# A change to a kernel

A Trainium2 kernel in raw Bass for eight cores. Each change is traced through the code before it is run; then its result is given, and at the end why.

## The reference

~~~python
import jax, jax.numpy as jnp
from jax import lax
import numpy as np
D_MODEL = 1024
BATCH = 8
SEQ = 8192
DEPTH = 1
EPS = 1e-6
D_FF = 2816
A_WIDTH = 1024
A_GROUPS = 8
A_GROUP_DIM = A_WIDTH // A_GROUPS
A_CHUNK = 128
B_HEADS = 4
B_KEY_DIM = D_MODEL // 2
B_VAL_DIM = D_MODEL
B_HEAD_K = B_KEY_DIM // B_HEADS
B_HEAD_V = B_VAL_DIM // B_HEADS
B_GATE_RANK = 16
B_GATE_TAU = 16.0
B_CHUNK = 64
IN_SIZES = (A_WIDTH, A_WIDTH,
            B_KEY_DIM, B_KEY_DIM,
            B_VAL_DIM, B_VAL_DIM,
            B_GATE_RANK,
            2 * D_MODEL)
D_IN = sum(IN_SIZES)
kernel_name = "hybrid_gmlp_gla_macaron_block"
def _rmsnorm(x, g):
    xf = x.astype(jnp.float32)
    y = xf * lax.rsqrt(jnp.mean(xf * xf, axis=-1, keepdims=True) + EPS)
    return (y * g.astype(jnp.float32)).astype(x.dtype)
def _layernorm(x, g, b):
    xf = x.astype(jnp.float32)
    mu = jnp.mean(xf, axis=-1, keepdims=True)
    var = jnp.mean(jnp.square(xf - mu), axis=-1, keepdims=True)
    y = (xf - mu) * lax.rsqrt(var + EPS)
    return (y * g.astype(jnp.float32) + b.astype(jnp.float32)).astype(x.dtype)
def _swiglu(x, w_in, w_out):
    a, b = jnp.split(x @ w_in, 2, axis=-1)
    return (jax.nn.silu(a) * b) @ w_out
def _split(z, sizes):
    idx = [int(i) for i in np.cumsum(sizes)[:-1]]
    return jnp.split(z, idx, axis=-1)
def _gmlp_mixer(u, v, ln_g, ln_b, w_s, b_s):
    bsz, s, _ = u.shape
    u = jax.nn.gelu(u, approximate=False)
    v = _layernorm(jax.nn.gelu(v, approximate=False), ln_g, ln_b)
    v = v.reshape(bsz, s // A_CHUNK, A_CHUNK, A_GROUPS, A_GROUP_DIM)
    mask = jnp.tril(jnp.ones((A_CHUNK, A_CHUNK), dtype=bool))
    ws = jnp.where(mask[None], w_s, jnp.zeros_like(w_s))
    sp = jnp.einsum('gij,bnjgc->bnigc', ws, v) + b_s.T[None, None, :, :, None]
    return u * sp.reshape(bsz, s, A_WIDTH)
def _gla_mixer(q, k, v, r, a_lr, w_alpha, b_alpha, head_g):
    bsz, s, _ = q.shape
    n = s // B_CHUNK
    f32 = jnp.float32
    log_a = jax.nn.log_sigmoid((a_lr @ w_alpha + b_alpha).astype(f32)) / B_GATE_TAU
    def heads(t, d):
        return t.astype(f32).reshape(bsz, n, B_CHUNK, B_HEADS, d).transpose(0, 3, 1, 2, 4)
    qh = heads(q, B_HEAD_K) * (B_HEAD_K ** -0.5)
    kh = heads(k, B_HEAD_K)
    vh = heads(v, B_HEAD_V)
    bcum = jnp.cumsum(heads(log_a, B_HEAD_K), axis=3)
    b_mid = bcum[:, :, :, B_CHUNK // 2 - 1:B_CHUNK // 2, :]
    b_last = bcum[:, :, :, -1, :]
    q_in = qh * jnp.exp(bcum - b_mid)
    k_in = kh * jnp.exp(b_mid - bcum)
    scores = jnp.einsum('bhnik,bhnjk->bhnij', q_in, k_in)
    cmask = jnp.tril(jnp.ones((B_CHUNK, B_CHUNK), dtype=bool))
    scores = jnp.where(cmask, scores, 0.0)
    o_intra = jnp.einsum('bhnij,bhnjv->bhniv', scores, vh)
    q_out = qh * jnp.exp(bcum)
    k_st = kh * jnp.exp(b_last[:, :, :, None, :] - bcum)
    decay = jnp.exp(b_last)
    def step(state, xs):
        qn, kn, vn, dn = xs
        o = jnp.einsum('bhik,bhkv->bhiv', qn, state)
        state = dn[..., None] * state + jnp.einsum('bhjk,bhjv->bhkv', kn, vn)
        return state, o
    s0 = jnp.zeros((bsz, B_HEADS, B_HEAD_K, B_HEAD_V), f32)
    xs = (jnp.moveaxis(q_out, 2, 0), jnp.moveaxis(k_st, 2, 0),
          jnp.moveaxis(vh, 2, 0), jnp.moveaxis(decay, 2, 0))
    _, o_inter = lax.scan(step, s0, xs)
    o = o_intra + jnp.moveaxis(o_inter, 0, 2)
    o = o.transpose(0, 2, 3, 1, 4).reshape(bsz, s, B_HEADS, B_HEAD_V)
    o = o * lax.rsqrt(jnp.mean(o * o, axis=-1, keepdims=True) + EPS) * head_g.astype(f32)
    o = o.reshape(bsz, s, B_VAL_DIM).astype(v.dtype)
    return o * jax.nn.silu(r)
def setup_inputs(seed: int = 0) -> dict:
    key = jax.random.key(seed)
    ks = iter(jax.random.split(key, 32))
    L = DEPTH
    def w(shape, fan_in):
        return jax.random.normal(next(ks), shape, jnp.float32) * fan_in ** -0.5
    def gain(shape):
        return 1.0 + 0.1 * jax.random.normal(next(ks), shape, jnp.float32)
    def small(shape, scale):
        return scale * jax.random.normal(next(ks), shape, jnp.float32)
    return {
        "x": jax.random.normal(next(ks), (BATCH, SEQ, D_MODEL), jnp.float32),
        "ffn1_norm": gain((L, D_MODEL)),
        "ffn1_w_in": w((L, D_MODEL, 2 * D_FF), D_MODEL),
        "ffn1_w_out": w((L, D_FF, D_MODEL), D_FF),
        "mix_norm": gain((L, D_MODEL)),
        "w_in": w((L, D_MODEL, D_IN), D_MODEL),
        "b_gate": small((L, 2 * D_MODEL), 0.1),
        "a_ln_gain": gain((L, A_WIDTH)),
        "a_ln_bias": small((L, A_WIDTH), 0.02),
        "a_w_s": w((L, A_GROUPS, A_CHUNK, A_CHUNK), A_CHUNK),
        "a_b_s": gain((L, A_GROUPS, A_CHUNK)),
        "b_w_alpha": w((L, B_GATE_RANK, B_KEY_DIM), B_GATE_RANK),
        "b_b_alpha": small((L, B_KEY_DIM), 0.5),
        "b_head_norm": gain((L, B_HEADS, B_HEAD_V)),
        "w_proj_a": w((L, A_WIDTH, D_MODEL), A_WIDTH),
        "w_proj_b": w((L, B_VAL_DIM, D_MODEL), B_VAL_DIM),
        "w_o": w((L, D_MODEL, D_MODEL), D_MODEL),
        "ffn2_norm": gain((L, D_MODEL)),
        "ffn2_w_in": w((L, D_MODEL, 2 * D_FF), D_MODEL),
        "ffn2_w_out": w((L, D_FF, D_MODEL), D_FF),
        "final_norm": gain((D_MODEL,)),
    }
def reference(x, ffn1_norm, ffn1_w_in, ffn1_w_out, mix_norm, w_in, b_gate,
              a_ln_gain, a_ln_bias, a_w_s, a_b_s, b_w_alpha, b_b_alpha, b_head_norm,
              w_proj_a, w_proj_b, w_o, ffn2_norm, ffn2_w_in, ffn2_w_out, final_norm):
    for l in range(DEPTH):
        x = x + 0.5 * _swiglu(_rmsnorm(x, ffn1_norm[l]), ffn1_w_in[l], ffn1_w_out[l])
        h = _rmsnorm(x, mix_norm[l])
        z = h @ w_in[l]
        u_a, v_a, q_b, k_b, v_b, r_b, alr_b, g = _split(z, IN_SIZES)
        gate_a, gate_b = jnp.split(jax.nn.sigmoid(g + b_gate[l]), 2, axis=-1)
        y_a = _gmlp_mixer(u_a, v_a, a_ln_gain[l], a_ln_bias[l], a_w_s[l], a_b_s[l]) @ w_proj_a[l]
        y_b = _gla_mixer(q_b, k_b, v_b, r_b, alr_b, b_w_alpha[l], b_b_alpha[l],
                         b_head_norm[l]) @ w_proj_b[l]
        x = x + (gate_a * y_a + gate_b * y_b) @ w_o[l]
        x = x + 0.5 * _swiglu(_rmsnorm(x, ffn2_norm[l]), ffn2_w_in[l], ffn2_w_out[l])
    return _rmsnorm(x, final_norm)
~~~

## The kernel

This version passes the check below. Parts that the changes do not touch are left out, as marked.

~~~python
import bisect
import numpy as np
from contextlib import ExitStack
import concourse.bass as bass
import concourse.mybir as mybir
from concourse.bass_utils import run_bass_kernel_spmd
F32 = mybir.dt.float32
BF16 = mybir.dt.bfloat16
AF = mybir.ActivationFunctionType
ALU = mybir.AluOpType
D = 1024
DFF = 2816
NF = DFF // 128
T = 512
# ... lines 15 to 25 left out
class PT:
    __slots__ = ("bank", "ops", "left")
    def __init__(self):
        self.bank = None
        self.ops = []
        self.left = 0
class Op:
    __slots__ = ("eng", "fn", "deps", "idx", "signal", "sigidx", "dma", "sem", "semval",
                 "cost", "lat", "tab", "dcost", "order", "start", "end", "alloc", "pts", "prio")
class Prog:
# ... lines 36 to 44 left out
    def add(self, eng, fn, reads=(), writes=(), dma_sem=None, cost=100, lat=0, tab=None, dcost=0,
            alloc=(), after=(), prio=None):
        i = len(self.ops)
        deps = set(after)
        for k in reads:
            w = self.lw.get(k)
            if w is not None:
                deps.add(w)
        for k in writes:
            w = self.lw.get(k)
            if w is not None:
                deps.add(w)
            r = self.rd.get(k)
            if r:
                deps.update(r)
        for k in writes:
            self.lw[k] = i
            self.rd[k] = []
        for k in reads:
            if k in self.rd:
                self.rd[k].append(i)
            else:
                self.rd[k] = [i]
        deps.discard(i)
        op = Op()
        op.eng, op.fn, op.deps, op.idx = eng, fn, deps, i
        op.signal, op.sigidx = False, -1
        op.dma = dma_sem is not None
        op.sem, op.semval = dma_sem, 0
        op.cost, op.lat, op.tab, op.dcost = cost, lat, tab, dcost
        op.order = -1
        op.start = op.end = 0
        op.alloc = list(alloc)
        op.pts = {k for k in list(reads) + list(writes) if isinstance(k, PT)}
        op.prio = i if prio is None else prio
        for p in op.pts:
            p.ops.append(i)
            p.left += 1
        self.ops.append(op)
        return i
# ... lines 85 to 253 left out
    def emit(self, nc, es):
# ... lines 255 to 257 left out
        for e in self.ENGS:
            n = self.sig_cnt[e] // EPOCH + 1
            eng_sems[e] = [es.enter_context(nc.semaphore(f"e_{e}_{k}")) for k in range(n)]
# ... lines 261 to 298 left out
        def _(e):
            run("pe", e)
        @block.scalar
        def _(e):
            run("act", e)
        @block.vector
        def _(e):
            run("dve", e)
        @block.gpsimd
        def _(e):
            run("pool", e)
        @block.sync
        def _(e):
# ... lines 312 to 317 left out
def build_nc(n_tok=SEQ):
    assert n_tok % T == 0
    n_pass = n_tok // T
    nc = bass.Bass("TRN2", target_bir_lowering=False, dynamic_dma_scratch_size=8192)
    P = Prog()
    es = ExitStack()
    def dram_in(name, shape):
        return nc.dram_tensor(name, list(shape), F32, kind="ExternalInput").ap()
# ... lines 326 to 339 left out
    y_d = nc.dram_tensor("y", [n_pass, 128, 8, T], F32, kind="ExternalOutput").ap()
    x2_d = nc.dram_tensor("s_x2", [128, 8, T], F32, kind="Internal").ap()
    w_scr = {k: nc.dram_tensor("s_" + k, list(v.shape[:-1]) + [v.shape[-1] + 64], BF16,
                               kind="Internal").ap()[:, :, 0:v.shape[-1]] for k, v in w_src.items()}
# ... lines 344 to 354 left out
    class Buf:
        def __init__(self, start, dt, chunk, shift=0):
            self.g, self.dt, self.n = at_g[start] + shift if isinstance(start, str) else start, dt, chunk
            self.size = chunk * (4 if dt is F32 else 2) // 1024
        def ap(self, c=0, k=1):
            if self.dt is F32:
                o = self.g * 256 + c * self.n
                return arena[:, o:o + k * self.n]
            o = self.g * 512 + c * self.n
            return arena_b[:, o:o + k * self.n]
        def key(self, c=0, k=1):
            a = self.g + c * self.size
            return [("A", i) for i in range(a, a + k * self.size)]
    X = [Buf("x0", F32, T), Buf("x1", F32, T), Buf("EE", F32, T)]
    H = [Buf("h0", BF16, T), Buf("h1", BF16, T), Buf("u", BF16, T, 44)]
# ... lines 370 to 379 left out
    EE = Buf("EE", F32, T)
# ... lines 381 to 386 left out
    RS = [Buf("rstd", F32, T), Buf("tabA", F32, T), Buf("tabA", F32, T, 2)]
# ... lines 388 to 392 left out
    RING = [Buf(at_g["ring"] + 8 * i, BF16, 4096) for i in range(NRING)]
# ... lines 394 to 397 left out
    ones_b = sb("ones_b", (128, 128), BF16)
    smask = sb("smask", (128, T), F32)
    cols = sb("cols", (128, 96), F32)
# ... lines 401 to 403 left out
    CN_F1, CN_MX, CN_F2, CN_FIN, CN_BG, CN_HG = 0, 8, 16, 24, 32, 48
# ... lines 405 to 415 left out
    def pa(p, a=0, z=512):
        return ps[p.bank][:, a:z]
# ... lines 418 to 424 left out
    state = {"at": 0, "wcnt": 0, "hold": ()}
    def next_at():
        state["at"] += 1
        return state["at"] % 4
    def pe(items, reads, writes, n=512, start=True, stop=True, alloc=(), after=()):
        items = [(o, list(pp)) for o, pp in items]
        k = sum(len(pp) for _, pp in items)
        def fn(e):
            ins = None
            for o, pp in items:
                m = len(pp)
                oa = o()
                for i, (l, r) in enumerate(pp):
                    ins = e.matmul(oa, l, r, start=start and i == 0, stop=stop and i == m - 1)
            return ins
        return P.add("pe", fn, reads, writes, cost=c_mm(n, k), lat=PE_LAT, alloc=alloc, after=after)
    def act(fn, reads, writes, n=512, k=1, tab=None, cost=None, after=()):
        return P.add("act", fn, reads, writes, cost=cost or c_act(n, k), lat=75, tab=tab, after=after)
    def dve(fn, reads, writes, n=512, k=1, fast=1):
        return P.add("dve", fn, reads, writes, cost=c_dve(n, k, fast), lat=90)
    def pool(fn, reads, writes, cost):
        return P.add("pool", fn, reads, writes, cost=cost, lat=60)
    DMA_PLAIN, DMA_CAST = 1 / 345.0, 1 / 280.0
    def dma(eng, out, in_, reads, writes, sem, nbytes, cast=False, after=()):
        return P.add(eng, lambda e: e.dma_start(out=out, in_=in_), reads, writes, dma_sem=sem,
                     cost=550 if eng == "pool" else 60, dcost=nbytes * (DMA_CAST if cast else DMA_PLAIN),
                     after=after)
    bg = []
    def step(n=1):
        for _ in range(min(n, len(bg))):
            bg.pop(0)()
    def flush():
        step(len(bg))
    seen = set()
    def next_slot():
# ... lines 460 to 466 stand in the diff
        buf, q = (RING[slot], f"{slot}") if dst is None else (dst, f"e{dst.g}")
        d = buf.ap()[:, 0:n]
# ... lines 469 to 479 stand in the diff
        for g in range(4):
            loads.append(dma("sp", WST.ap(g), w_src[kind][j][:, g * 1024:(g + 1) * 1024], [], WST.key(g),
                             f"wst{g}", 524288))
# ... lines 483 to 488 stand in the diff
            after=after)
    def convert(name, after):
        i = MW[name]
        seen.add(("mw", i))
        dma("pool", w_scr["mw"][i], w_src["mw"][i], [], [("scr", "mw", i)], f"cv{i}", 2097152, cast=True, after=after)
    def convert_p(j, after):
        i = MW[f"p{j}"]
        seen.add(("mw", i))
        src, scr = w_src["mw"][i], w_scr["mw"][i]
        pst = Buf("EE", F32, 2048, 8 * (j % 2))
        half = Buf("at", BF16, 2048, 4 * (j % 2))
        dma("pool", scr[:, 0:2048], src[:, 0:2048], [], [("scr", "mw", i, 0)], f"pc{j}", 1048576, cast=True,
            after=after)
        dma("sp", pst.ap(), src[:, 2048:4096], [], pst.key(), f"ps{j % 2}", 1048576, after=after if j < 2 else ())
        for kc in range(8):
            act(lambda e, kc=kc: e.activation(
                out=half.ap()[:, kc * 256:(kc + 1) * 256], in_=pst.ap()[:, kc * 256:(kc + 1) * 256],
                func=AF.Copy, scale=cols[:, CN_HG + kc:CN_HG + kc + 1]),
                pst.key() + [("cols",)], half.key(), n=256)
        dma("sp", scr[:, 2048:4096], half.ap(), half.key(), [("scr", "mw", i)], f"pw{j % 2}", 524288)
    def stream_p(j):
        i = MW[f"p{j}"]
        slot = next_slot()
        seen.add(("mw", i))
        src = w_src["mw"][i]
        half = Buf(RING[slot].g, BF16, 2048)
        pst = Buf("B", F32, 2048, 8 * (j % 2))
        dma("pool", half.ap(0), src[:, 0:2048], [], half.key(0), f"pc{slot}", 1048576, cast=True,
            after=state["hold"])
        dma("sp", pst.ap(), src[:, 2048:4096], [], pst.key(), f"ps{j % 2}", 1048576, after=state["hold"])
        def scale(e):
# ... lines 520 to 534 left out
        slot = stream("mw", MW[name], after=state["hold"] if new and name != "g0" else ())
# ... lines 536 to 545 left out
    def setup():
# ... lines 547 to 576 left out
        v(lambda e: e.tensor_scalar(out=bgh, in0=cols[:, CN_BG:CN_BG + 16], scalar1=0.5,
                                    scalar2=None, op0=ALU.mult), [("cols",)], [("bgh",)], n=16)
        v(lambda e: e.tensor_scalar(out=nba, in0=cols[:, CN_BA:CN_BA + 4], scalar1=-1.0,
                                    scalar2=None, op0=ALU.mult), [("cols",)], [("nba",)], n=16)
# ... lines 581 to 583 left out
        def wsm32(e):
            ins = None
            for g in range(8):
                ins = e.tensor_tensor(out=wm[:, g * 128:(g + 1) * 128], in0=wst_st[:, g * 128:(g + 1) * 128],
                                      in1=u_st, op=ALU.mult)
            return ins
        v(wsm32, k_ws + k_u, k_wm, n=2000)
        pp = [PT(), PT()]
        for part in range(3):
# ... lines 593 to 595 left out
            for half in range(2):
                pe([(lambda p=pp[half]: pa(p), [(ones_b[:], hi[:, half * 512:(half + 1) * 512])])],
                   [("ones",)] + k_hi, [pp[half]], start=part == 0, stop=part == 2,
                   alloc=[pp[half]] if part == 0 else ())
        def tabf(e):
            ins = None
            for g in range(8):
                ins = e.scalar_tensor_tensor(
                    out=TABA.ap()[:, g * 128:(g + 1) * 128], in0=pa(pp[g // 4], (g % 4) * 128, (g % 4 + 1) * 128),
                    scalar=cols[:, CN_LB + g:CN_LB + g + 1], in1=bs_st[:, g * 128:(g + 1) * 128],
                    op0=ALU.mult, op1=ALU.add)
            return ins
        v(tabf, pp + [("cols",)] + k_bs, TABA.key(), n=2000)
    def setup_state():
# ... lines 610 to 620 stand in the diff
    def rstd_of(p, r):
        act(lambda e: e.activation(out=RS[r].ap(), in_=pa(p), func=AF.Ln, bias=eps_c, scale=1.0 / D),
            [p, ("cols",)], RS[r].key(), tab=TAB_EXP)
        act(lambda e: e.activation(out=RS[r].ap(), in_=RS[r].ap(), func=AF.Exp, scale=-0.5),
            RS[r].key(), RS[r].key(), tab=TAB_EXP)
    def norm_head(r=0, ns=0, quick=False):
        if not quick:
            acc = NSETS[ns][1]
            dve(lambda e: e.tensor_reduce(out=nrm[:, 0:16], in_=acc.ap().rearrange("p (b t) -> p b t", t=32),
                                          axis=mybir.AxisListType.X, op=ALU.add, apply_transpose=True),
                acc.key(), [("nrm", 0)])
            def gather(e):
                ins = None
                for q in range(1, 4):
                    ins = e.tensor_copy(out=nrm[0:32, 16 * q:16 * q + 16], in_=nrm[32 * q:32 * q + 32, 0:16])
                return ins
            dve(gather, [("nrm", 0)], [("nrm", 1)], n=30, k=3)
            dve(lambda e: e.tensor_reduce(out=nrm[0:32, 64:80],
                                          in_=nrm[0:32, 0:64].rearrange("p (q b) -> p b q", q=4),
                                          axis=mybir.AxisListType.X, op=ALU.add),
                [("nrm", 0), ("nrm", 1)], [("nrm", 2)], n=64)
            sm = nrm[0:32, 64:80]
            pool(lambda e: e.tensor_scalar(out=sm, in0=sm, scalar1=1.0 / D, scalar2=EPS, op0=ALU.mult, op1=ALU.add),
                 [("nrm", 2)], [("nrm", 2)], 240)
            pool(lambda e: e.tensor_tensor(out=sm, in0=sm, in1=neg16[0:32, :], op=ALU.pow),
                 [("nrm", 2), ("negh",)], [("nrm", 2)], 3000)
            def spread(e):
                ins = None
                for q in range(1, 4):
                    ins = e.tensor_copy(out=nrm[32 * q:32 * q + 32, 64:80], in_=sm)
                return ins
            dve(spread, [("nrm", 2)], [("nrm", 3)], n=30, k=3)
            dve(lambda e: e.transpose(out=RS[r].ap(), in_=nrm[:, 64:80].unsqueeze(2).to_broadcast([128, 16, 32])),
                [("nrm", 2), ("nrm", 3)], RS[r].key())
            return
        p = PT()
        pe([(lambda: pa(p), [(ones_b[:], SQB.ap())])], [("ones",)] + SQB.key(), [p], alloc=[p])
        rstd_of(p, r)
    def norm_finish(b, cn, hb=None, r=0, ns=0, quick=False):
        def one(c):
            src = X[b].ap(c)
            dst, key = (src, X[b].key(c)) if hb is None else (H[hb].ap(c), H[hb].key(c))
            dve(lambda e: e.scalar_tensor_tensor(
                out=dst, in0=src, scalar=cols[:, cn + c:cn + c + 1], in1=RS[r].ap(), op0=ALU.mult, op1=ALU.mult),
                X[b].key(c) + RS[r].key() + [("cols",)], key, n=560)
        return [lambda: norm_head(r, ns, quick)] + [lambda c=c: one(c) for c in range(8)]
    def raw_in(b, cn, hb, c, eng):
        g = cols[:, cn + c:cn + c + 1]
        if eng == "act":
            act(lambda e: e.activation(out=H[hb].ap(c), in_=X[b].ap(c), func=AF.Copy, scale=g),
                X[b].key(c) + [("cols",)], H[hb].key(c), n=560)
        else:
# ... lines 673 to 689 stand in the diff
            kk = [k for x in keys[a:z] for k in x]
            last = pe([(lambda a=a, z=z: pa(p), pairs[a:z])], wkeys + kk, [p], start=a == 0, stop=z == len(pairs),
                      alloc=[p] if a == 0 else ())
        return last
    def HK(hb):
        return [H[hb].key(c) for c in range(8)]
    def ffn_evict(ba, bb, B, c, r):
        i = next_at()
        if r is None:
            act(lambda e: e.activation(out=AT.ap(i), in_=pa(ba), func=AF.Silu), [ba], AT.key(i), tab=TAB_SILU)
            dve(lambda e: e.tensor_tensor(out=B.ap(c), in0=pa(bb), in1=AT.ap(i), op=ALU.mult),
# ... lines 701 to 703 left out
        dve(lambda e: e.tensor_tensor(out=AT.ap(i), in0=pa(ba), in1=RS[r].ap(), op=ALU.mult),
            [ba] + RS[r].key(), AT.key(i))
        act(lambda e: e.activation(out=AT.ap(i), in_=AT.ap(i), func=AF.Silu), AT.key(i), AT.key(i), tab=TAB_SILU)
        dve(lambda e: e.tensor_tensor(out=AT.ap(i2), in0=pa(bb), in1=RS[r].ap(), op=ALU.mult),
            [bb] + RS[r].key(), AT.key(i2))
        dve(lambda e: e.tensor_tensor(out=B.ap(c), in0=AT.ap(i), in1=AT.ap(i2), op=ALU.mult),
            AT.key(i) + AT.key(i2), B.key(c))
    def ffn_in(hb, slot, j, B, r=None):
        W = RING[slot].ap().rearrange("p (g k n) -> p g k n", g=4, k=8)
        wk = Buf(RING[slot].g, BF16, 1024)
        last = None
        for jj in range(2):
            tiles = []
            for g in (2 * jj, 2 * jj + 1):
                p = PT()
                last = dense(p, [(W[:, g, kc, :], H[hb].ap(kc)) for kc in range(8)], wk.key(g), HK(hb))
                tiles.append(p)
# ... lines 721 to 723 left out
    def ffn_in_wide(hb, slot, j, B, r=None):
# ... lines 725 to 736 left out
    def ffn_row(slot, m, B, cut=True):
        W = slot.ap()[:, 0:NF * 128].rearrange("p (k n) -> p k n", k=NF)
        p = PT()
# ... lines 740 to 742 left out
    def ffn_out(b, slot, m, B, ns=0, quick=False):
        p, last = ffn_row(RING[slot], m, B, ns == 0)
        dve(lambda e: e.scalar_tensor_tensor(
            out=X[b].ap(m), in0=pa(p), scalar=0.5, in1=X[b].ap(m), op0=ALU.mult, op1=ALU.add),
            [p] + X[b].key(m), X[b].key(m))
        norm_sq(b, m, ns, quick)
        return last
    def ffn_out2(slot, m, B):
        i = m % 4
        dma("sp", XR.ap(i), x_d[2, :, m, :], [], XR.key(i), f"xr{i}", 262144)
        p, last = ffn_row(RING[slot], m, B, False)
        dve(lambda e: e.scalar_tensor_tensor(
            out=XR.ap(i), in0=pa(p), scalar=0.5, in1=XR.ap(i), op0=ALU.mult, op1=ALU.add),
            [p] + XR.key(i), XR.key(i))
        dma("sp", x2_d[:, m, :], XR.ap(i), XR.key(i), [("x2s", m)], f"xs{i}", 262144)
        return last
    def ffn(b, hb, kin, kout, hooks=None):
        hooks = hooks or {}
        for j in range(11):
            ffn_in(hb, stream(kin, j), j, BB[0])
        flush()
        for m in range(8):
            ffn_out(b, stream(kout, m), m, BB[0])
            if m in hooks:
                hooks[m]()
    def ffn_last(b, hb):
        for j in range(11):
            (ffn_in_wide if j == 0 else ffn_in)(hb, stream("f2i", j), j, BB[0], 0)
        sl = [RING[stream("f2o", m)] if m < 5 else stream("f2o", m, dst=Buf("u", BF16, 4096, 8 * (m - 5)))
# ... lines 772 to 777 stand in the diff
                cuts = [0, 14, 18, 20, 21, NF] if a == 0 and m == 0 else [0, 18, NF] if a == 0 and m == 1 else [0, NF]
                for k0, k1 in zip(cuts[:-1], cuts[1:]):
                    pe([(lambda p=p: pa(p, 0, n), [(W[:, kc, :], BB[0].ap(kc)[:, a:z]) for kc in range(k0, k1)])],
                       sl[m].key() + [k for c in range(k0, k1) for k in BB[0].key(c)], [p], n=n,
                       start=k0 == 0, stop=k1 == NF, alloc=[p] if k0 == 0 else ())
                xs = X[b].ap(m)[:, a:z]
                kx = [("xp", m, a)]
                dve(lambda e, p=p, xs=xs: e.scalar_tensor_tensor(
                    out=xs, in0=pa(p, 0, n), scalar=0.5, in1=xs, op0=ALU.mult, op1=ALU.add),
                    [p] + X[b].key(m), kx, n=n)
                o = ACC if m == 0 else SQ
                oi = o.ap(0 if m == 0 else m % 4)[:, 0:n]
                ko = o.key(0 if m == 0 else m % 4)
                act(lambda e, xs=xs, oi=oi: e.activation(out=oi, in_=xs, func=AF.Square), kx, ko, n=n)
                if m > 0:
# ... lines 793 to 798 stand in the diff
            rs = RS[0].ap()[:, 0:n]
            act(lambda e: e.activation(out=rs, in_=pa(ph, 0, n), func=AF.Ln, bias=eps_c, scale=1.0 / D),
# ... lines 801 to 815 stand in the diff
        p = PT()
        def fn(e):
            ins = None
            for kc in range(8):
                j = kc % 4
                ins = e.matmul(ps[p.bank][32 * j:32 * j + 32, :], walr[:, kc, :], H[hb].ap(kc),
                               start=kc < 4, stop=kc >= 4, tile_position=(0, 32 * j))
            return ins
        P.add("pe", fn, [("walr",)] + [k for x in HK(hb) for k in x], [p], cost=640, lat=PE_LAT, alloc=[p])
        i = next_at()
        t = AT.ap(i)[0:32, :]
        dve(lambda e: e.tensor_copy(out=t, in_=pa(p)[0:32, :]), [p], AT.key(i))
        for q in range(1, 4):
            o, ko = (t, AT.key(i)) if q < 3 else (ALR.ap()[0:32, :], [("alr", 0)] + ALR.key())
            dve(lambda e, q=q, o=o: e.tensor_tensor(out=o, in0=pa(p)[32 * q:32 * q + 32, :], in1=t, op=ALU.add),
                [p] + AT.key(i), ko)
        def spread(e):
            ins = None
            for q in range(1, 4):
                ins = e.tensor_copy(out=ALR.ap()[32 * q:32 * q + 32, :], in_=ALR.ap()[0:32, :])
            return ins
        dve(spread, [("alr", 0)], ALR.key(), n=256, k=3)
        decay_ps[:] = [PT() for _ in range(4)]
        pp = list(decay_ps)
        def heads(e):
            ins = None
            for h in range(4):
                r = slice(32 * h, 32 * h + 32)
                ins = e.matmul(pa(pp[h]), wal4[r, h * 128:(h + 1) * 128], ALR.ap()[r, :], start=True, stop=True,
                               tile_position=(32 * h, 0))
            return ins
        return lambda: P.add("pe", heads, ALR.key() + [("wal4",)], pp, cost=430, lat=PE_LAT, alloc=pp)
    decay_ps = []
    def decay_head(h, par):
        p = decay_ps[h]
        i = next_at()
        act(lambda e: e.activation(out=AT.ap(i), in_=pa(p), func=AF.Exp, scale=-1.0, bias=nba[:, h:h + 1]),
            [p, ("nba",)], AT.key(i), n=620, tab=TAB_EXP)
        act(lambda e: e.activation(out=AT.ap(i), in_=AT.ap(i), func=AF.Ln, bias=one_c),
            AT.key(i) + [("cols",)], AT.key(i), n=620, tab=TAB_EXP)
        E1, E2 = EE.ap(2 * h), EE.ap(2 * h + 1)
        dve(lambda e: e.tensor_tensor_scan(out=E2, data0=smask[:], data1=AT.ap(i), initial=0.0,
                                           op0=ALU.mult, op1=ALU.add),
            [("smask",)] + AT.key(i), EE.key(2 * h + 1), n=1080)
        act(lambda e: e.activation(out=E1, in_=E2, func=AF.Exp, scale=-1.0 / 16.0),
            EE.key(2 * h + 1), EE.key(2 * h), tab=TAB_EXP)
        act(lambda e: e.activation(out=E2, in_=E2, func=AF.Exp, scale=1.0 / 16.0),
            EE.key(2 * h + 1), EE.key(2 * h + 1), tab=TAB_EXP)
        dve(lambda e: e.tensor_copy(out=dcols[par][:, 4 * h:4 * h + 4],
                                    in_=E1.rearrange("p (s n) -> p s n", s=4)[:, :, 127]),
            EE.key(2 * h), [("dcol", par, h)], n=64)
# ... lines 867 to 872 left out
    def feat(slot, W, lo, hb):
        p = PT()
        dense(p, [(W[:, kc, lo:lo + 128], H[hb].ap(kc)) for kc in range(8)], RING[slot].key(), HK(hb))
        return p
    def tok(slot, W, s, hb):
        p = PT()
        dense(p, [(H[hb].ap(kc)[:, s * 128:(s + 1) * 128], W[:, kc, :]) for kc in range(8)],
              RING[slot].key(), HK(hb))
        return p
    def mix_k(hb):
        slot, W = mws("k")
        for h in range(4):
            p = feat(slot, W, h * 128, hb)
# ... lines 886 to 892 stand in the diff
    def mix_q(hb):
        slot, W = mws("q")
        for h in range(4):
            p = feat(slot, W, h * 128, hb)
            dve(lambda e, h=h, p=p: e.scalar_tensor_tensor(
                out=MT.ap(h), in0=pa(p), scalar=QSCALE, in1=EE.ap(2 * h), op0=ALU.mult, op1=ALU.mult),
                [p] + EE.key(2 * h), MT.key(h))
            step(1)
    def scores(s):
        tk = slice(s * 128, (s + 1) * 128)
        p = PT()
        pe([(lambda h=h: pa(p, h * 128, (h + 1) * 128), [(MT.ap(4 + h)[:, tk], MT.ap(h)[:, tk])]) for h in range(4)],
           MK + MQ, [p], n=128, alloc=[p])
        dve(lambda e: e.tensor_tensor(out=SC.ap(s), in0=pa(p),
                                      in1=mask4[:].rearrange("p h n -> p (h n)"), op=ALU.mult),
            [p, ("mask4",)], SC.key(s))
    def state_step(s, par):
# ... lines 910 to 912 left out
        for hp in range(2):
            p = PT()
            pe([(lambda h=h, p=p: pa(p, (h % 2) * 256, (h % 2) * 256 + 256),
                 [(KTv[:, h, s, :], V.ap(2 * s + h // 2)[:, (h % 2) * 256:(h % 2) * 256 + 256])])
                for h in (2 * hp, 2 * hp + 1)], KT.key(hp) + V.key(2 * s + hp), [p], n=256, alloc=[p])
            def up(e, hp=hp, p=p):
                ins = None
                for h in (2 * hp, 2 * hp + 1):
                    a = (h % 2) * 256
                    ins = e.scalar_tensor_tensor(out=R.ap(hp)[:, a:a + 256], in0=R.ap(hp)[:, a:a + 256],
                                                 scalar=dp[:, 4 * h + sp_:4 * h + sp_ + 1],
                                                 in1=pa(p, a, a + 256), op0=ALU.mult, op1=ALU.add)
# ... lines 925 to 961 left out
    def layer_norm(s):
        bn, mvv, _ = st(s)
# ... lines 964 to 993 left out
    def out_chunk(s):
        tk = slice(s * 128, (s + 1) * 128)
        _, _, ss = st(s)
# ... lines 997 to 1051 left out
    def mix_gate(hb, hooks=()):
        for j in range(4):
# ... lines 1054 to 1057 left out
            for jj in range(2):
# ... lines 1059 to 1072 left out
                dve(lambda e, i1=i1, b4=b4, tb=tb: e.scalar_tensor_tensor(
                    out=TMP.ap(tb), in0=AT.ap(i1), scalar=1.0, in1=pa(b4), op0=ALU.add, op1=ALU.mult),
# ... lines 1075 to 1077 left out
                dve(lambda e, i2=i2, b3=b3: e.scalar_tensor_tensor(
                    out=AT.ap(i2), in0=AT.ap(i2), scalar=1.0, in1=pa(b3), op0=ALU.add, op1=ALU.mult),
                    AT.key(i2) + [b3], AT.key(i2))
                dve(lambda e, i2=i2, tb=tb, m=m: e.tensor_tensor(
                    out=MT.ap(m), in0=TMP.ap(tb), in1=AT.ap(i2), op=ALU.add),
                    AT.key(i2) + TMP.key(tb), MT.key(m))
                step(1)
    def mix_out(b, hooks=(), raw=None):
        for g in range(2):
            slot, W = mws(f"wo{g}")
            for mi in range(4):
                m = 4 * g + mi
                p = PT()
                dense(p, [(W[:, kc, mi * 128:(mi + 1) * 128], MT.ap(kc)) for kc in range(8)],
                      RING[slot].key(), [MT.key(c) for c in range(8)], (6, 7) if m < 2 else None)
                dve(lambda e, m=m, p=p: e.scalar_tensor_tensor(
                    out=X[b].ap(m), in0=pa(p), scalar=0.5, in1=X[b].ap(m), op0=ALU.mult, op1=ALU.add),
                    [p] + X[b].key(m), X[b].key(m))
                norm_sq(b, m)
                if raw is not None:
                    raw_in(b, CN_F2, raw, m, "act")
                step(1)
                if m in hooks:
                    hooks[m]()
    later = []
    def decay_hooks(hb, par):
        return {1: lambda: later.append(decay_alr(hb)), 2: lambda: (later.pop()(), decay_head(0, par)), 3: lambda: decay_head(1, par),
# ... lines 1105 to 1138 stand in the diff
        for b, j in order:
# ... lines 1140 to 1148 stand in the diff
        setup()
        slot = {}
        for t in range(11):
            for b, m in ((2, t - 3), (0, t), (1, t - 1)):
                if not 0 <= m < 8:
                    continue
                if m not in slot:
                    slot[m] = stream("f1o", m)
# ... lines 1157 to 1160 left out
                if b == 0 and m in (1, 4):
                    convert(names.pop(0), [e])
                if b == 0 and m < 2:
                    convert_p(m, [e])
                if (b, m) == (0, 7):
                    for f in norm_finish(0, CN_MX, 0, 0, 0, True):
                        f()
                    decay_alr(0)()
                    for h in range(4):
                        decay_head(h, 0)
                if (b, m) == (1, 7):
                    bg.extend([lambda: None] * 8 + norm_finish(1, CN_MX, 1, 0, 2))
        setup_state()
    def shared_f2(fin):
        load_x(2, 2, x2_d)
        slot = {}
        for b, j in [(0, 0), (0, 1), (1, 0), (1, 1)] + [(b, j) for j in range(2, 11) for b in range(2)]:
            if j not in slot:
                slot[j] = stream("f2i", j)
            if (b, j) == (1, 0):
                flush()
            if (b, j) == (0, 4):
                bg.extend([(lambda c=c: norm_sq(2, c)) for c in range(8)])
            if (b, j) == (1, 10):
                bg.extend(norm_finish(2, CN_MX, 0))
            ffn_in(b, slot[j], j, BB[b])
        slot = {}
        hooks = decay_hooks(0, 0)
        for t in range(9):
            for b, m in ((0, t), (1, t - 1)):
                if not 0 <= m < 8:
                    continue
                if m not in slot:
                    slot[m] = stream("f2o", m)
                ffn_out(b, slot[m], m, BB[b], 1 + b)
                step(4)
                if (b, m) == (0, 7):
                    f = final(0, 1)
                    f[0]()
                    fin.extend(f[1:])
            if t in hooks:
                flush()
                hooks[t]()
# ... lines 1204 to 1210 stand in the diff
    for p in range(n_pass):
        b = p % 2
        last = p + 1 == n_pass
        h1 = (p + 1) % 2 if p > 1 else None
        hm = p % 2
        h2 = hm
        bg.extend(fin)
        mix_k(hm)
        mix_q(hm)
        if p != 0 and p != 2:
            flush()
        mix_vb(hm, b)
        flush()
        if p == 2:
            load_x(2, 0, x2_d)
        if p > 1 and not last:
            load_x(p + 1)
        mix_va(hm)
        mix_r(hm, b)
        mix_u(hm)
        if p > 1 and not last:
# ... lines 1232 to 1239 stand in the diff
        flush()
        fin = []
        if p == 0:
            fin = [lambda: None] * 4 + norm_finish(0, CN_F2, 0)
            continue
        if last:
            norm_head()
            ffn_last(b, h2)
            break
        bg.extend(norm_finish(b, CN_F2, h2))
# ... lines 1250 to 1253 left out
        ffn(1 - b, h1, "f1i", "f1o")
        hm = h1
        bg.extend(norm_finish(1 - b, CN_MX, hm))
        ffn(b, h2, "f2i", "f2o", decay_hooks(hm, 1 - b))
        fin = final(p)
    P.emit(nc, es)
    es.close()
    return nc
def _colmat(v):
    v = np.asarray(v, np.float32).reshape(-1, 128)
    return v.T
# ... lines 1265 to 1268 left out
def make_in_maps(inputs, n_tok=SEQ, n_cores=8):
    f = lambda k: np.ascontiguousarray(np.asarray(inputs[k], np.float32))
    n_pass = n_tok // T
    ar = np.arange
    cols = np.zeros((128, 96), np.float32)
# ... lines 1274 to 1329 left out
def unpack(ys, n_tok=SEQ):
# ... lines 1331 to 1340 left out
~~~

## The check

Each version is built for the chip and then run in the instruction-level simulator with its race detector on. The run must end, and the outputs must be finite and agree with the reference within bounds. A version can fail by a data race, a semaphore race, a deadlock, NaN or inf, wrong values, a read of memory that it has not written, or a refusal by the build. The simulator fills memory that was never written with NaN and refuses most reads of bytes that still belong to an earlier tile.

## Change 1, to the kernel above

~~~diff
--- before.py
+++ after.py
@@ -460,7 +460,7 @@
         slot = state["wcnt"] % NRING
         state["wcnt"] += 1
         return slot
-    def stream(kind, j, after=(), dst=None):
+    def stream(kind, j, after=(), dst=None, store=True):
         src, scr = w_src[kind][j], w_scr[kind][j]
         n = src.shape[-1]
         slot = next_slot() if dst is None else None
@@ -469,11 +469,12 @@
         if (kind, j) not in seen:
             seen.add((kind, j))
             dma("pool", d, src, [], buf.key(), f"wc{q}", 128 * n * 4, cast=True, after=after)
-            dma("sp", scr, d, buf.key(), [("scr", kind, j)], f"ws{q}", 128 * n * 2)
+            if store:
+                dma("sp", scr, d, buf.key(), [("scr", kind, j)], f"ws{q}", 128 * n * 2)
         else:
             dma("sp", d, scr, [("scr", kind, j), ("scr", kind, j, 0)], buf.key(), f"w{q}", 128 * n * 2, after=after)
         return slot if dst is None else dst
-    def stream_staged(kind, j):
+    def stream_staged(kind, j, hook=None):
         slot = next_slot()
         loads = []
         seen.add((kind, j))
@@ -483,6 +484,8 @@
             kk = Buf(RING[slot].g, BF16, 1024).key(g)
             act(lambda e, g=g: e.copy(out=RING[slot].ap()[:, g * 1024:(g + 1) * 1024], in_=WST.ap(g)),
                 WST.key(g), kk, n=1024)
+            if g == 1 and hook:
+                hook()
         return slot, loads
     def store_w(slot, kind, j, after=()):
         dma("sp", w_scr[kind][j], RING[slot].ap(), RING[slot].key(), [("scr", kind, j)], f"ws{slot}", 1048576,
@@ -610,11 +613,11 @@
         v(lambda e: e.memset(R.ap(0, 2), 0.0), [], R.key(0, 2), n=1024)
         v(lambda e: e.memset(SBF.ap(0), 0.0), [], SBF.key(0), n=1024)
     NSETS = [([0, 1, 2, 3], ACC), ([0, 1], ACC), ([2], Buf("sq", F32, T, 6))]
-    def norm_sq(b, c, ns=0, quick=False):
+    def norm_sq(b, c, ns=0, quick=False, after=()):
         tiles, acc = NSETS[ns]
         i = tiles[c % len(tiles)]
         sq, ksq = (acc.ap(), acc.key()) if c == 0 else (SQ.ap(i), SQ.key(i))
-        act(lambda e: e.activation(out=sq, in_=X[b].ap(c), func=AF.Square), X[b].key(c), ksq)
+        act(lambda e: e.activation(out=sq, in_=X[b].ap(c), func=AF.Square), X[b].key(c), ksq, after=after)
         if c > 0:
             o, ko = (SQB.ap(), SQB.key()) if c == 7 and quick else (acc.ap(), acc.key())
             dve(lambda e: e.tensor_tensor(out=o, in0=acc.ap(), in1=sq, op=ALU.add), acc.key() + ksq, ko)
@@ -673,17 +676,17 @@
             dve(lambda e: e.tensor_scalar(out=H[hb].ap(c), in0=X[b].ap(c), scalar1=g, scalar2=1.0,
                                           op0=ALU.mult, op1=ALU.mult),
                 X[b].key(c) + [("cols",)], H[hb].key(c))
-    def load_x(p, b=None, src=None, after=()):
+    def load_x(p, b=None, src=None, after=(), cc=range(8)):
         b = p % 2 if b is None else b
         last = None
-        for c in range(8):
+        for c in cc:
             s_ = x_d[p, :, c, :] if src is None else src[:, c, :]
             last = dma("sp", X[b].ap(c), s_, [] if src is None else [("x2s", c)], X[b].key(c), f"x{b}{c}",
                        128 * T * 4, after=after)
         return last
-    def store_y(p, c):
+    def store_y(p, c, after=()):
         b = p % 2
-        dma("sp", y_d[p, :, c, :], X[b].ap(c), X[b].key(c), [("y", b, c)], f"y{b}{c}", 128 * T * 4)
+        dma("sp", y_d[p, :, c, :], X[b].ap(c), X[b].key(c), [("y", b, c)], f"y{b}{c}", 128 * T * 4, after=after)
     def dense(p, pairs, wkeys, keys, cuts=None):
         cuts = [0] + list(cuts or []) + [len(pairs)]
         for a, z in zip(cuts[:-1], cuts[1:]):
@@ -772,6 +775,7 @@
               for m in range(8)]
         def piece(a, z):
             n = z - a
+            fold = []
             for m in range(8):
                 W = sl[m].ap()[:, 0:NF * 128].rearrange("p (k n) -> p k n", k=NF)
                 p = PT()
@@ -793,6 +797,16 @@
                     t, kt_ = (SQB.ap()[:, 0:n], SQB.key()) if m == 7 else (ACC.ap()[:, 0:n], ACC.key())
                     dve(lambda e, t=t, oi=oi: e.tensor_tensor(out=t, in0=ACC.ap()[:, 0:n], in1=oi, op=ALU.add),
                         ACC.key() + ko, kt_, n=n)
+                gm = cols[:, CN_FIN + m:CN_FIN + m + 1]
+                if m < 7:
+                    fold.append(lambda xs=xs, gm=gm, kx=kx: dve(
+                        lambda e: e.tensor_scalar(out=xs, in0=xs, scalar1=gm, scalar2=1.0, op0=ALU.mult, op1=ALU.mult),
+                        kx + [("cols",)], kx, n=n))
+                    if m > 1:
+                        fold.pop(0)()
+                else:
+                    act(lambda e, xs=xs, gm=gm: e.activation(out=xs, in_=xs, func=AF.Copy, scale=gm),
+                        kx + [("cols",)], kx, n=n)
             ph = PT()
             pe([(lambda: pa(ph, 0, n), [(ones_b[:], SQB.ap()[:, 0:n])])], [("ones",)] + SQB.key(), [ph], n=n,
                alloc=[ph])
@@ -801,15 +815,14 @@
                 [ph, ("cols",)], RS[0].key(), tab=TAB_EXP, n=n)
             act(lambda e: e.activation(out=rs, in_=rs, func=AF.Exp, scale=-0.5), RS[0].key(), RS[0].key(),
                 tab=TAB_EXP, n=n)
-            for m in range(8):
-                xs = X[b].ap(m)[:, a:z]
-                dve(lambda e, m=m, xs=xs: e.scalar_tensor_tensor(
-                    out=xs, in0=xs, scalar=cols[:, CN_FIN + m:CN_FIN + m + 1], in1=rs, op0=ALU.mult, op1=ALU.mult),
-                    RS[0].key() + [("cols",), ("xp", m, a)], [("xp", m, a)], n=n)
-                if m % 4 == 3:
-                    ys = X[b].ap(m - 3, 4).rearrange("p (c n) -> p c n", c=4)[:, :, a:z]
-                    dma("sp", y_d[n_pass - 1, :, m - 3:m + 1, a:z], ys, [("xp", i, a) for i in range(m - 3, m + 1)],
-                        [("yp", m, a)], f"yl{m}{a}", 512 * n * 4)
+            for f in fold:
+                f()
+            for m in (0, 4):
+                ys = X[b].ap(m, 4).rearrange("p (c n) -> p c n", c=4)[:, :, a:z]
+                ky = [("xp", i, a) for i in range(m, m + 4)]
+                dve(lambda e, ys=ys: e.tensor_tensor(out=ys, in0=ys, in1=rs.unsqueeze(1).to_broadcast([128, 4, n]),
+                                                     op=ALU.mult), RS[0].key() + ky, ky, n=4 * n)
+                dma("sp", y_d[n_pass - 1, :, m:m + 4, a:z], ys, ky, [("yp", m, a)], f"yl{m}{a}", 512 * n * 4)
         for a, z in ((0, 256), (256, 384), (384, 512)):
             piece(a, z)
     def decay_alr(hb):
@@ -886,7 +899,7 @@
             dve(lambda e, h=h, p=p: e.tensor_tensor(out=MT.ap(4 + h), in0=pa(p), in1=EE.ap(2 * h + 1), op=ALU.mult),
                 [p] + EE.key(2 * h + 1), MT.key(4 + h))
             if h % 2 == 1:
-                P.add("sp", lambda e, h=h: e.dma_start_transpose(
+                state["tk"] = P.add("sp", lambda e, h=h: e.dma_start_transpose(
                     out=KTv[:, h - 1:h + 1, :, :].rearrange("p h s n -> p (h s) n"), in_=MT.ap(3 + h, 2)),
                     MT.key(3 + h, 2), KT.key(h // 2), dma_sem=f"tk{h // 2}", cost=100, dcost=2000)
             step(1)
@@ -1105,34 +1118,33 @@
                 4: lambda: decay_head(2, par), 5: lambda: decay_head(3, par)}
     def shared_f1():
         setup0()
-        slot = {0: stream_staged("f1i", 0)[0]}
+        warm = PT()
+        pe([(lambda: pa(warm, 0, 128), [(ones_b[:], ones_b[:])]) for _ in range(48)], [("ones",)], [warm], n=256,
+           alloc=[warm])
+        slot = {0: stream_staged("f1i", 0, lambda: load_x(0, cc=range(4)))[0]}
         lx = [0, 0, 0]
-        lx[0] = load_x(0)
-        def first(b, s):
-            p = PT()
+        lx[0] = load_x(0, cc=range(4, 8))
+        def first(b):
             for c in range(8):
                 raw_in(b, CN_F1, b, c, "dve")
-                sqc = Buf("sq", BF16, T).ap(c % 4)
-                kq = Buf("sq", BF16, T).key(c % 4)
-                act(lambda e, c=c, sqc=sqc: e.activation(out=sqc, in_=X[b].ap(c), func=AF.Square), X[b].key(c), kq)
-                pe([(lambda p=p: pa(p), [(ones_b[:], sqc)])], [("ones",)] + kq, [p], start=c == 0, stop=c == 7,
-                   alloc=[p] if c == 0 else ())
-            rstd_of(p, b)
-        first(0, 0)
+                if b == 0:
+                    norm_sq(b, c, 0, True)
+            for c in range(8 * b):
+                norm_sq(b, c, 0, True)
+            norm_head(b, 0, True)
+        first(0)
         e0 = ffn_in_wide(0, slot[0], 0, BB[0], 0)
         lx[1] = load_x(1)
-        first(1, 0)
+        first(1)
         slot[1], loads = stream_staged("f1i", 1)
         e1 = ffn_in_wide(1, slot[0], 0, BB[1], 1)
-        slot[2] = stream("f1i", 2, after=[loads[2]])
+        slot[2] = stream("f1i", 2, after=[loads[1]], store=False)
         cast2 = P.lw[RING[slot[2]].key()[0]]
-        slot[3] = stream("f1i", 3, after=[loads[3]])
+        slot[3] = stream("f1i", 3, after=[loads[3]], store=False)
+        slot[4] = stream("f1i", 4, after=[cast2], store=False)
         lx[2] = load_x(2, 2, after=[cast2])
         ffn_in(0, slot[1], 1, BB[0], 0)
         e1 = ffn_in(1, slot[1], 1, BB[1], 1)
-        for c in range(8):
-            norm_sq(2, c, 0, True)
-        bg.extend(norm_finish(2, CN_F1, 2, 2, 0, True))
         order = [(b, j) for j in (2, 3, 4) for b in (0, 1)] + [(2, j) for j in range(5)] + [
             (b, j) for j in range(5, 11) for b in range(3)]
         names = ["k", "q", "vb0", "vb1", "va0", "va1", "r0", "r1", "u0", "u1"]
@@ -1140,9 +1152,12 @@
             if (b, j) == (2, 0):
                 flush()
             if j not in slot:
-                slot[j] = stream("f1i", j, after=[lx[2]] if j == 4 else ())
+                slot[j] = stream("f1i", j)
             e = ffn_in(b, slot[j], j, BB[b], b if b < 2 else None)
-            if b == 2 and j < 2:
+            if b == 1 and j == 2:
+                bg.extend([(lambda c=c, e=e: [norm_sq(2, i, 0, after=[e]) for i in (c, c + 1)]) for c in (0, 2, 4, 6)])
+                bg.extend(norm_finish(2, CN_F1, 2, 2))
+            if (b, j) in ((2, 0), (2, 1), (1, 2), (1, 3), (1, 4)):
                 store_w(slot[j], "f1i", j, after=[e])
             if b == 0 and j >= 3:
                 convert(names.pop(0), [e])
@@ -1204,7 +1219,7 @@
         fin.extend(final(1, 2))
     def final(p, ns=0):
         f = norm_finish(p % 2, CN_FIN, None, 0, ns)
-        return [f[0]] + [(lambda c=c: (f[1 + c](), store_y(p, c))) for c in range(8)]
+        return [f[0]] + [(lambda c=c: (f[1 + c](), store_y(p, c, [state["tk"]] if p < 2 else ()))) for c in range(8)]
     assert n_pass >= 3
     shared_f1()
     fin = []
@@ -1232,8 +1247,9 @@
             bg.extend([(lambda c=c, b=b: (norm_sq(1 - b, c), norm_sq(1 - b, c + 1))) for c in range(0, 8, 2)])
             bg.extend([lambda: None] + norm_finish(1 - b, CN_F1, h1))
         if p == 0:
-            mix_gate(hm, {3: lambda: (decay_alr(1)(), decay_head(0, 1))})
-            mix_out(b, {0: lambda: decay_head(1, 1), 1: lambda: decay_head(2, 1), 2: lambda: decay_head(3, 1)})
+            mix_gate(hm, {3: lambda: later.append(decay_alr(1))})
+            mix_out(b, {0: lambda: (later.pop()(), decay_head(0, 1)), 1: lambda: decay_head(1, 1),
+                        2: lambda: decay_head(2, 1), 3: lambda: decay_head(3, 1)})
         else:
             mix_gate(hm)
             mix_out(b, raw=h2 if last else None)
~~~

### Trace

1. Hunks in order.
- `stream` gains `store`, which gates the scratch write on `ws{q}`.
- `stream_staged` gains `hook`, called after copy g=1.
- `norm_sq`, `load_x` and `store_y` gain `after` or `cc`.
- `ffn_last` gains a `fold` list on DVE/ACT keyed `("xp",m,a)`, and one `[128,4,n]` multiply and DMA per four chunks, on `yl0{a}` and `yl4{a}`.
- `mix_k` records the transpose op in `state["tk"]`.
- `shared_f1` gains a `warm` PSUM tile, new load order, `norm_sq`/`norm_head` in `first`, slots 2 to 4 cast without store, deferred norm of X[2], and stores after `ffn_in(1,j)`.
- `final` passes `after`.
- Pass 0 moves the decay heads from `mix_gate` into `mix_out`.

2. `warm`: 48 items, each `ones_b` by `ones_b` into `pa(warm, 0, 128)`, one pair each, so `start` and `stop` are True every time. Is `ones_b` written? The op reads `("ones",)` after `setup0()`. The removed `first` also read that key directly after `setup0()`, so its writer comes earlier in program order and `add` takes it from `self.lw`. Output 128 by 128 fp32 is 512 bytes, inside one bank. Nobody reads the result; the next user of the bank is subject to the same allocation as any PT.

3. The hook puts `load_x(0, cc=range(4))` between WST copies 1 and 2. Could it overwrite WST(2) before the copy? That needs WST to share bytes with x0. `stream_staged("f1i", 1)` fills WST after X[0] has been loaded, while X[0] is still needed as the residual of f1o, so the two are disjoint. Chunks 0..3 then 4..7 cover all eight, each on its own `x0{c}`.

4. `first(0)`: for c=0, `norm_sq` squares into ACC; c=1..6 square into SQ and add into ACC; c=7 adds into SQB because `quick` is True. `norm_head(0,0,True)` multiplies ones by SQB and runs Ln and Exp into RS[0]. `first(1)`: `range(8*b)` is 0 to 7, the same chain to RS[1]. ACC, SQ and SQB are reused across b under keys, so WAR edges exist: the ACC write for b=1 waits for the c=7 add of b=0, and the SQB write waits for the matmul. Rounding one per-partition sum to bf16 before a 128-way sum is a small error. RS[1] is tabA, but `tabf` writes TABA only in `setup()`, later in program order.

5. Slots: 0 and 1 staged, then 2, 3, 4 by `next_slot` in the same order as before. Now `slot[4]` is present when j=4 arrives. Slots 2..4 are cast without store, then `store_w` follows `ffn_in(1,j)` for j=2,3,4, and follows `(2,0)`, `(2,1)` as earlier. Does every f1i piece reach scratch? j=0..4 by `store_w`, j=5..10 by `stream` with the default. `store_w` writes `RING[slot].ap()`, 4096 columns; `ffn_in` views the slot as g=4, k=8, n=128, also 4096. The key `("scr",kind,j)` is written, so the later read has an edge. Could `ws2` be met by the wrong increment? The next store from slot 2 follows a refill that carries a WAR edge on this store, so two are not in flight together. No omission remains.

6. Norm of X[2]. At (1,2), four pairs of `norm_sq` plus nine items of `norm_finish(2, CN_F1, 2, 2)` enter `bg`. They are drained at latest by `flush()` at (2,0), before `ffn_in(2, slot[0], ...)` reads H[2]. `e` and `c` are bound as defaults, and `after=[e]` points backward. X[2] was loaded by `load_x(2, 2, after=[cast2])`, keyed. ACC is free by then, the b=1 chain having ended in program order.

7. The same chain is no longer quick, so `norm_head` takes the nrm route. It reads `neg16[0:32, :]` under `("negh",)` on Pool. Who writes it? This call precedes `setup()` in program order; in the earlier version the first such route was at (1,7), after `setup()`. If the memset stands in `setup0`, there is an edge; if it stands in `setup`, the power would read unwritten bytes with no edge. The bodies holding that memset are left out, so nothing printed decides it. This is the riskiest open place. The other parts of nrm are written in the chain: `[:,0:16]`, then gathers 16:64 on 32 partitions, 64:80, then the spread. RS[2] is 2 KiB past RS[1], so they do not overlap.

8. `ffn_last`, piece (0,256): m=0 and m=1 append; m=2 appends and pops m=0; m=6 pops m=4; 5 and 6 remain and run after the Exp; m=7 is scaled on ACT. Each of eight is scaled once. Is the square taken before scaling? Square reads kx and is added before the fold op that writes kx, giving a WAR edge. `xs`, `gm`, `kx` are bound per m, and the delayed lambdas hold their own values.

9. The final multiply: `ys` is `[128,4,256]`, `rs.unsqueeze(1).to_broadcast([128,4,n])` matches; both inputs lie in SBUF and start at partition 0, so the quadrant hazard the Trainium skill describes on its VectorE page for two SBUF inputs does not arise. In-place with equal patterns is elementwise. m=0 waits on keys 0..3, m=4 on 4..7. The DMA reads `ky` after the multiply. The next piece's Ln writes RS[0].key() with WAR edges on both multiplies. Names `yl00`, `yl40`, `yl0256`, `yl4256`, `yl0384`, `yl4384` are distinct.

10. `final`: is `state["tk"]` set before use? `final(0,1)` and `final(1,2)` come from `shared_f2`; their list goes to `fin`, drained by `step` in a later `mix_k`. Passes 0 and 1 ran `mix_k` already, and `P.add` returns an index that exists. All edges point backward, so no cycle is introduced; later p get `()`.

11. Pass 0 decay: hook 3 runs the ALR part and appends the returned lambda; `mix_out` m=0 pops it and emits the four head matmuls, then heads 0..3 at m=0..3. `later` holds one entry, popped once. `decay_ps` is set in the first part, and its tiles are allocated only at the matmul. EE is rewritten after `mix_q` read it. Does ALR survive the gap? `decay_hooks` leaves ALR live between t=1 and t=2 while `norm_sq` runs on ACC and SQ, so those do not alias. The remaining ACT and DVE writes of the gate touch AT, TMP and MT; the ALR declaration is left out, so that overlap stays undecided.

12. Weighing: no printed line gives a fault. The riskiest new access is the Pool read of `neg16` ahead of `setup()`, whose writer is not printed; if it failed, it would show as a read of unwritten memory. The ALR lifetime comes second, as wrong values. The stores, folds and ordering edges close on `self.lw` and `self.rd` in `add`. The forecast is a pass, with reserve for those two places.

Verdict before the run: it passes the check (chance of passing: 75 in 100).

### Result

The version passed the check.

## Why change 1 passed

A near version gave wrong values:

~~~text
output 0 (8, 8192, 1024): relative error 2.518e-01 (under 2e-2 is asked for); farthest at (6, 8087, 750): 10.65417766571045 for 4.885780334472656
~~~

From that version to this one:

~~~diff
--- before.py
+++ after.py
@@ -796,4 +796,6 @@
                 if m > 0:
                     t, kt_ = (SQB.ap()[:, 0:n], SQB.key()) if m == 7 else (ACC.ap()[:, 0:n], ACC.key())
+                    dve(lambda e, t=t, oi=oi: e.tensor_tensor(out=t, in0=ACC.ap()[:, 0:n], in1=oi, op=ALU.add),
+                        ACC.key() + ko, kt_, n=n)
                 gm = cols[:, CN_FIN + m:CN_FIN + m + 1]
                 if m < 7:
@@ -806,6 +808,4 @@
                     act(lambda e, xs=xs, gm=gm: e.activation(out=xs, in_=xs, func=AF.Copy, scale=gm),
                         kx + [("cols",)], kx, n=n)
-                    dve(lambda e, t=t, oi=oi: e.tensor_tensor(out=t, in0=ACC.ap()[:, 0:n], in1=oi, op=ALU.add),
-                        ACC.key() + ko, kt_, n=n)
             ph = PT()
             pe([(lambda: pa(ph, 0, n), [(ones_b[:], SQB.ap()[:, 0:n])])], [("ones",)] + SQB.key(), [ph], n=n,
@@ -1128,4 +1128,7 @@
             for c in range(8):
                 raw_in(b, CN_F1, b, c, "dve")
+                if b == 0:
+                    norm_sq(b, c, 0, True)
+            for c in range(8 * b):
                 norm_sq(b, c, 0, True)
             norm_head(b, 0, True)
~~~

The easiest place to break is the last pass's final norm in `ffn_last`. The change puts gain scaling of `xs` into the loop that gathers squares, and the sum must still take the squares of all eight chunks, each squared before its own scaling.

It holds because the `dve` add stays under `if m > 0:`. ACC takes the square for m=0, m=1..6 are added to it, and m=7 writes SQB, which the ones matmul sums. Each Square reads `kx` and is added before the fold or ACT scale that writes `kx`, so `deps` holds that order.

The near version had the add inside the m=7 `else` branch. Squares 1..6 were dropped, so SQB held two chunks of eight, and the rstd was about sqrt(8/2) = 2 times too large. The message agrees: 10.654/4.886 is about 2.18, and token 8087 lies in the last 512 (from 7680), in piece (384, 512). With one pass in sixteen wrong by about its own size, the relative error is about sqrt(1/16) = 0.25, against 2.518e-01.

The third hunk only reorders when `norm_sq` for b=1 is added; its values are the same. The deciding rule, that every square must reach the sum, comes from the code.

On a chip. No chip run of this version is shown, and a pass in the simulator leaves that open.

The trace in hindsight. Step 8 came nearest: it settles that the square is taken before scaling and that each chunk is scaled once. It never counts the adds into ACC and SQB, which is where the near version broke.

Step 1 is false in "moves the decay heads from `mix_gate` into `mix_out`": only `decay_head(0, 1)` and the four head matmuls move. Heads 1 to 3 already stood in `mix_out`, at hooks 0 to 2, and shift to 1 to 3, as step 11 has it.

Step 10 is wrong in "drained by `step` in a later `mix_k`": `fin` starts with four empty entries and `mix_k` calls `step(1)` four times, so the eight entries that `final(0, 1)` leaves after `f[0]()` and the nine that `final(1, 2)` gives are all drained after it. Its conclusion stands, since `state["tk"]` is read when each entry runs.

Steps 7 and 11 rested on left-out lines. The pass settles both in the simulator: `neg16` is written before its first read, and ALR survives the gap. Neither was a fault.

To carry over. When scaling is folded into a loop that also gathers a sum of squares, count that every iteration's add is issued, and that each square reads its chunk before the scale rewrites it.
